# Half-width block-doubling inversion in the delta-rule stages: new stage order, operands, waits and copies for i, y, z and x

A Trainium2 kernel in raw Bass, reviewed for correctness before it was run.

## The reference

~~~python
import math
import jax, jax.numpy as jnp
from jax import lax
import numpy as np
D_MODEL = 1024
BATCH = 1
SEQ = 512
DEPTH = 1
CHUNK = 64
N_META = 16
LEAD_PAD = CHUNK - N_META
A_HEADS = 16
A_KV_HEADS = 4
A_GROUP = A_HEADS // A_KV_HEADS
A_HEAD_DIM = 64
WINDOW = 128
WINDOW_CHUNKS = WINDOW // CHUNK
G_HEADS = 8
G_DK = 128
G_DV = 128
CONV_K = 4
FFN_HIDDEN = -(-8 * D_MODEL // (3 * 256)) * 256
ALPHA = (2 * DEPTH) ** 0.25
BETA_INIT = (8 * DEPTH) ** -0.25
A_Q = A_HEADS * A_HEAD_DIM
A_KV = A_KV_HEADS * A_HEAD_DIM
G_QK = G_HEADS * G_DK
G_VW = G_HEADS * G_DV
SPLITS = (A_Q, A_KV, A_KV, G_QK, G_QK, G_VW, G_VW, G_HEADS, G_HEADS, D_MODEL, D_MODEL)
SPLIT_IDX = [int(i) for i in np.cumsum(SPLITS)[:-1]]
PROJ_WIDTH = int(sum(SPLITS))
CONV_CH = 2 * G_QK + G_VW
kernel_name = "hybrid_swa_sink_gdn_gated_merge_deepnorm"
def _layernorm(x, g, b, eps=1e-5):
    xf = x.astype(jnp.float32)
    mu = jnp.mean(xf, -1, keepdims=True)
    var = jnp.mean(jnp.square(xf - mu), -1, keepdims=True)
    return ((xf - mu) * lax.rsqrt(var + eps) * g.astype(jnp.float32) + b.astype(jnp.float32)).astype(x.dtype)
def _l2norm(x, eps=1e-6):
    return x * lax.rsqrt(jnp.sum(x * x, -1, keepdims=True) + eps)
def _causal_depthwise_conv(x, w):
    c = x.shape[-1]
    return lax.conv_general_dilated(
        x, w.astype(x.dtype)[:, None, :], window_strides=(1,), padding=[(CONV_K - 1, 0)],
        dimension_numbers=('NWC', 'WIO', 'NWC'), feature_group_count=c)
def _sliding_window_sink_attention(q, k, v, sinks):
    b, lp = q.shape[:2]
    nc = lp // CHUNK
    qc = q.reshape(b, nc, CHUNK, A_KV_HEADS, A_GROUP, A_HEAD_DIM)
    def window_keys(t):
        tc = t.reshape(b, nc, CHUNK, A_KV_HEADS, A_HEAD_DIM)
        meta = jnp.broadcast_to(t[:, None, LEAD_PAD:CHUNK], (b, nc, N_META, A_KV_HEADS, A_HEAD_DIM))
        prev = [jnp.pad(tc[:, :nc - s], ((0, 0), (s, 0), (0, 0), (0, 0), (0, 0)))
                for s in range(WINDOW_CHUNKS - 1, 0, -1)]
        return jnp.concatenate([meta] + prev + [tc], axis=2)
    kb = window_keys(k)
    vb = window_keys(v)
    cid = jnp.arange(nc)
    parts = ([jnp.ones((nc, N_META), bool)]
             + [jnp.broadcast_to((cid - s >= 1)[:, None], (nc, CHUNK)) for s in range(WINDOW_CHUNKS - 1, 0, -1)]
             + [jnp.broadcast_to((cid >= 1)[:, None], (nc, CHUNK))])
    key_ok = jnp.concatenate(parts, axis=1)
    scores = jnp.einsum('bcqhgd,bckhd->bhgcqk', qc, kb,
                        preferred_element_type=jnp.float32) * (A_HEAD_DIM ** -0.5)
    scores = jnp.where(key_ok[:, None, :], scores, -jnp.inf)
    sink = jnp.broadcast_to(
        sinks.astype(jnp.float32).reshape(A_KV_HEADS, A_GROUP)[None, :, :, None, None, None],
        scores.shape[:-1] + (1,))
    probs = jax.nn.softmax(jnp.concatenate([scores, sink], axis=-1), axis=-1)[..., :-1]
    out = jnp.einsum('bhgcqk,bckhd->bcqhgd', probs.astype(v.dtype), vb)
    return out.reshape(b, lp, A_Q)
def _chunked_gated_delta_rule(q, k, v, beta, log_a):
    b, lp, h, dk = q.shape
    dv = v.shape[-1]
    nc = lp // CHUNK
    def to_chunks(t):
        t = t.reshape((b, nc, CHUNK, h) + t.shape[3:])
        return jnp.moveaxis(t, 3, 1)
    qc, kc, vc = to_chunks(q), to_chunks(k), to_chunks(v)
    bc = to_chunks(beta)
    g = jnp.cumsum(to_chunks(log_a), axis=-1)
    idx = jnp.arange(CHUNK)
    incl = idx[:, None] >= idx[None, :]
    strict = idx[:, None] > idx[None, :]
    decay = jnp.exp(jnp.where(incl, g[..., :, None] - g[..., None, :], -jnp.inf))
    kb = kc * bc[..., None]
    lmat = jnp.where(strict, jnp.einsum('bhnid,bhnjd->bhnij', kb, kc) * decay, 0.0)
    amat = lmat + jnp.eye(CHUNK, dtype=jnp.float32)
    rhs = jnp.concatenate([vc * bc[..., None], kb * jnp.exp(g)[..., None]], axis=-1)
    sol = lax.linalg.triangular_solve(amat, rhs, left_side=True, lower=True, unit_diagonal=True)
    u, w = sol[..., :dv], sol[..., dv:]
    aqk = jnp.einsum('bhnid,bhnjd->bhnij', qc, kc) * decay
    q_dec = qc * jnp.exp(g)[..., None]
    k_dec = kc * jnp.exp(g[..., -1:] - g)[..., None]
    g_last = jnp.exp(g[..., -1])
    def step(s, xs):
        q_i, k_i, u_i, w_i, a_i, gl = xs
        v_new = u_i - jnp.einsum('bhcd,bhde->bhce', w_i, s)
        o = jnp.einsum('bhcd,bhde->bhce', q_i, s) + jnp.einsum('bhij,bhje->bhie', a_i, v_new)
        s = s * gl[..., None, None] + jnp.einsum('bhcd,bhce->bhde', k_i, v_new)
        return s, o
    xs = tuple(jnp.moveaxis(t, 2, 0) for t in (q_dec, k_dec, u, w, aqk, g_last))
    s0 = jnp.zeros((b, h, dk, dv), jnp.float32)
    _, o = lax.scan(step, s0, xs)
    o = jnp.moveaxis(jnp.moveaxis(o, 0, 2), 1, 3)
    return o.reshape(b, lp, h, dv)
def _gated_deltanet(q, k, v, z, beta_logit, a_logit, conv_w, a_log, dt_bias, norm_g, valid):
    b, lp = q.shape[:2]
    out_dtype = q.dtype
    vmask = valid[None, :, None]
    qkv = jnp.concatenate([q, k, v], axis=-1) * vmask.astype(q.dtype)
    qkv = jax.nn.silu(_causal_depthwise_conv(qkv, conv_w)).astype(jnp.float32)
    qf, kf, vf = jnp.split(qkv, [G_QK, 2 * G_QK], axis=-1)
    qf = _l2norm(qf.reshape(b, lp, G_HEADS, G_DK)) * (G_DK ** -0.5)
    kf = _l2norm(kf.reshape(b, lp, G_HEADS, G_DK))
    vf = vf.reshape(b, lp, G_HEADS, G_DV)
    m = vmask.astype(jnp.float32)
    beta = jax.nn.sigmoid(beta_logit.astype(jnp.float32)) * m
    log_a = -jnp.exp(a_log.astype(jnp.float32)) * jax.nn.softplus(
        a_logit.astype(jnp.float32) + dt_bias.astype(jnp.float32)) * m
    o = _chunked_gated_delta_rule(qf, kf, vf, beta, log_a)
    o = o * lax.rsqrt(jnp.mean(o * o, -1, keepdims=True) + 1e-6) * norm_g.astype(jnp.float32)
    o = o * jax.nn.silu(z.astype(jnp.float32).reshape(b, lp, G_HEADS, G_DV))
    return o.reshape(b, lp, G_VW).astype(out_dtype)
def _token_mixer(h, valid, w_in, b_in, sinks, conv_w, a_log, dt_bias, norm_g, w_branch_a, w_branch_b, w_out, b_out):
    b, lp, _ = h.shape
    proj = h @ w_in + b_in
    aq, ak, av, gq, gk, gv, gz, gb, ga, mga, mgb = jnp.split(proj, SPLIT_IDX, axis=-1)
    ya = _sliding_window_sink_attention(
        aq.reshape(b, lp, A_HEADS, A_HEAD_DIM), ak.reshape(b, lp, A_KV_HEADS, A_HEAD_DIM),
        av.reshape(b, lp, A_KV_HEADS, A_HEAD_DIM), sinks)
    yb = _gated_deltanet(gq, gk, gv, gz, gb, ga, conv_w, a_log, dt_bias, norm_g, valid)
    merged = jax.nn.sigmoid(mga) * (ya @ w_branch_a) + jax.nn.sigmoid(mgb) * (yb @ w_branch_b)
    return merged @ w_out + b_out
def _swiglu_ffn(h, w_ffn_in, w_ffn_out):
    gate, up = jnp.split(h @ w_ffn_in, [FFN_HIDDEN], axis=-1)
    return (jax.nn.silu(gate) * up) @ w_ffn_out
def setup_inputs(seed: int = 0) -> dict:
    key = jax.random.key(seed)
    ks = jax.random.split(key, 24)
    f32 = jnp.float32
    def nrm(k, shape, scale):
        return jax.random.normal(k, shape, f32) * scale
    dt = jnp.exp(jax.random.uniform(ks[9], (DEPTH, G_HEADS), f32, math.log(1e-3), math.log(1e-1)))
    return {
        'x': nrm(ks[0], (BATCH, SEQ, D_MODEL), 1.0),
        'meta': nrm(ks[1], (N_META, D_MODEL), 1.0),
        'ln_in_g': 1.0 + nrm(ks[2], (D_MODEL,), 0.02),
        'ln_in_b': nrm(ks[3], (D_MODEL,), 0.02),
        'w_in': nrm(ks[4], (DEPTH, D_MODEL, PROJ_WIDTH), D_MODEL ** -0.5),
        'b_in': nrm(ks[5], (DEPTH, PROJ_WIDTH), 0.02),
        'attn_sinks': nrm(ks[6], (DEPTH, A_HEADS), 1.0),
        'conv_w': nrm(ks[7], (DEPTH, CONV_K, CONV_CH), CONV_K ** -0.5),
        'a_log': jnp.log(jax.random.uniform(ks[8], (DEPTH, G_HEADS), f32, 1.0, 16.0)),
        'dt_bias': dt + jnp.log(-jnp.expm1(-dt)),
        'gdn_norm_g': 1.0 + nrm(ks[10], (DEPTH, G_DV), 0.02),
        'w_branch_a': nrm(ks[11], (DEPTH, A_Q, D_MODEL), BETA_INIT * A_Q ** -0.5),
        'w_branch_b': nrm(ks[12], (DEPTH, G_VW, D_MODEL), BETA_INIT * G_VW ** -0.5),
        'w_out': nrm(ks[13], (DEPTH, D_MODEL, D_MODEL), BETA_INIT * D_MODEL ** -0.5),
        'b_out': nrm(ks[14], (DEPTH, D_MODEL), 0.02),
        'ln1_g': 1.0 + nrm(ks[15], (DEPTH, D_MODEL), 0.02),
        'ln1_b': nrm(ks[16], (DEPTH, D_MODEL), 0.02),
        'w_ffn_in': nrm(ks[17], (DEPTH, D_MODEL, 2 * FFN_HIDDEN), D_MODEL ** -0.5),
        'w_ffn_out': nrm(ks[18], (DEPTH, FFN_HIDDEN, D_MODEL), BETA_INIT * FFN_HIDDEN ** -0.5),
        'ln2_g': 1.0 + nrm(ks[19], (DEPTH, D_MODEL), 0.02),
        'ln2_b': nrm(ks[20], (DEPTH, D_MODEL), 0.02),
    }
def reference(x, meta, ln_in_g, ln_in_b, w_in, b_in, attn_sinks, conv_w, a_log, dt_bias, gdn_norm_g,
              w_branch_a, w_branch_b, w_out, b_out, ln1_g, ln1_b, w_ffn_in, w_ffn_out, ln2_g, ln2_b):
    b = x.shape[0]
    lp = x.shape[1] + CHUNK
    lead = jnp.zeros((b, LEAD_PAD, D_MODEL), x.dtype)
    metas = jnp.broadcast_to(meta.astype(x.dtype)[None], (b, N_META, D_MODEL))
    h = jnp.concatenate([lead, metas, x], axis=1)
    valid = jnp.arange(lp) >= LEAD_PAD
    h = _layernorm(h, ln_in_g, ln_in_b)
    for l in range(DEPTH):
        mix = _token_mixer(h, valid, w_in[l], b_in[l], attn_sinks[l], conv_w[l], a_log[l], dt_bias[l],
                           gdn_norm_g[l], w_branch_a[l], w_branch_b[l], w_out[l], b_out[l])
        h = _layernorm(ALPHA * h + mix, ln1_g[l], ln1_b[l])
        h = _layernorm(ALPHA * h + _swiglu_ffn(h, w_ffn_in[l], w_ffn_out[l]), ln2_g[l], ln2_b[l])
    return h[:, CHUNK:]
_drawn_inputs = setup_inputs
def setup_inputs(seed=0):
    import zlib
    import numpy as np
    out = dict(_drawn_inputs(seed))
    spreads = {}
    factors = {'meta': 4.492,
     'ln_in_b': 2.799,
     'b_in': 8.0,
     'attn_sinks': 200.0,
     'gdn_norm_g': 27.684,
     'b_out': 3.285,
     'ln1_g': 2.746,
     'ln1_b': 2.758,
     'ln2_g': 22.744,
     'ln2_b': 23.696,
     'w_branch_a': 5.884}
    for name, (base, spread) in spreads.items():
        noise = np.random.default_rng([zlib.crc32(name.encode()), seed]).standard_normal(out[name].shape)
        drawn = base * np.exp(spread * noise) if base else spread * noise
        out[name] = __import__('jax').numpy.asarray(drawn.astype(out[name].dtype))
    for name, factor in factors.items():
        out[name] = (out[name] * factor).astype(out[name].dtype)
    return out
~~~

## The kernel before

This version passed the check below.

Parts that the change does not touch are left out, as marked.

~~~python
from contextlib import ExitStack
import numpy as np
import concourse.bass as bass
from concourse import mybir
F32 = mybir.dt.float32
F32R = mybir.dt.float32r
ALU = mybir.AluOpType
ACT = mybir.ActivationFunctionType
AX_X = mybir.AxisListType.X
P = 128
D = 1024
KT = D // P
SEQ = 512
META = 16
NT = META + SEQ
HALF = NT // 2
TT = SEQ // P
ATT_CHUNK = 64
NAC = SEQ // ATT_CHUNK
WIN = 2 * ATT_CHUNK
A_HEADS, A_KV, DH = 16, 4, 64
GH, DK = 8, 128
CONV_K = 4
FFN = -(-8 * D // (3 * 256)) * 256
FT = FFN // P
ALPHA = 2.0 ** 0.25
NORMS = TT + 1
LATE = 3
RING = 3
B_GDN = 0
B_BA = 3 * GH
B_Z = B_BA + 1
B_SIDE = B_Z + GH
SIDE_AKV = 4
SIDE_AQ = SIDE_AKV + KT
SIDE = SIDE_AQ + 2 * KT
B_BB = B_SIDE + SIDE
B_BA2 = B_BB + KT
B_OUT = B_BA2 + KT
B_F1 = B_OUT + KT
B_F2 = B_F1 + 2 * FT
NBLOCKS = B_F2 + FT
C_IDENT, C_INCL, C_GT, C_ONES, C_LEVEL = 0, 1, 2, 3, 4
LEVELS = 7
NCONST = C_LEVEL + LEVELS
COL_BIAS = 0
NBIAS = B_BB
COL_CONV = NBIAS
COL_NORM = COL_CONV + 3 * GH * CONV_K
COL_SINK = COL_NORM + 1
NCOLS = COL_SINK + 8
R_LNIN, R_BOUT, R_LN1, R_LN2, NROWS = 0, 2, 3, 5, 7
S_BIAS, S_ALOG, S_DT, NSHORT = 0, 16, 24, 32
LN_EPS, NORM_EPS = 1e-5, 1e-6
def chunk_of(n):
    return (0, META) if n == 0 else (META + P * (n - 1), P)
INPUT_TILES = [0, 1, TT, *range(2, TT)]
def token_span(i):
    t = INPUT_TILES[i]
    return (0, META) if t == TT else (META + P * t, P)
def on_vector(i):
    return i == 1 or i >= 4 and i % 2 == 0
def levels_of(n):
    return META.bit_length() - 1 if n == 0 else LEVELS
def bank_uses():
    use, count = {}, [0] * 8
# ... lines 67 to 72 left out
    add(5, "decays")
    for stage, n, g in delta_order():
        add(4 + g + 2 * WHICH_BANK[stage[0]], stage, n, g)
    for j in range(4):
        add(4 + j, "values", j)
# ... lines 78 to 81 left out
            add(1 + 2 * (a // 2 % 2), "pv", a // 2)
    for t in range(TT):
        add(4 + t, "out", 0, t)
    for t in range(TT):
        add(t, "out", 1, t)
    for t in range(TT):
        add(4 + 2 * (t % 2), "h1T", t)
    for half in range(2):
        for t in range(TT):
            add(t + 4 * (1 - half), "ffn", half, t)
    return use
def filled_before(use, key):
    bank, count = use[key]
    return count - sum(1 for k, (b, c) in use.items()
                       if b == bank and c < count and k[0] in ("out", "ffn") and k[2] == TT - 1)
WHICH_BANK = {"k": 0, "q": 1, "v": 0, "d": 1, "g": 0, "w": 1, "i": 0, "y": 1, "z": 0, "x": 1,
              "s": 0, "p": 1, "r": 0, "o": 1, "t": 0, "f": 1}
OUTPUTS_AFTER = "y2"
def delta_order():
    order = []
    for n in range(TT + 1):
        stages = ["k"] + ["q"] * (n > 0) + ["v", "d", "g"] + ["w"] * (n > 0) + ["i"]
        last = levels_of(n) - 1
        for level in range(1, last + 1):
            stages += [f"y{level}", f"z{level}"] + [f"x{level}"] * (level < last)
        stages += ["s"] * (n > 0) + ["p"] + ["r", "o"] * (n > 0) + ["t"] * (n < TT)
        for stage in stages:
            order += [(stage, n, g) for g in range(2)]
            if stage == OUTPUTS_AFTER and n > 1:
                order += [("f", n - 1, g) for g in range(2)]
    return order + [("f", TT, g) for g in range(2)]
BEHIND = {("t", 1): 18, ("d", 1): 10, ("w", 1): 5, ("i", 0): 8, ("i", 1): 8}
TAIL_BLOCKS = 2
HEAD_BLOCKS = 4
ATT_LAG = 3
def plan():
    todo = [("block", b) for b in range(B_SIDE)]
    todo.insert(B_Z + 2, ("logits",))
    todo.insert(B_Z + 6, ("decays",))
    side = [(b, k) for b in range(B_SIDE, B_BB) for k in range(KT)]
    def step(side, count):
        for _ in range(min(count, len(side))):
            b, k = side.pop(0)
            todo.append(("side", b, k))
            if k == KT - 1:
                todo.append(("sideend", b))
    order = delta_order()
    spread = len(side) - TAIL_BLOCKS * KT
    shares = np.cumsum([0] + [BEHIND.get((stage, g), 2) for stage, n, g in order])
    for m, (stage, n, g) in enumerate(order):
        if (stage, n, g) == ("f", TT, 0):
            step(side, len(side) - KT)
        todo.append(("delta", stage, n, g))
        step(side, int(spread * shares[m + 1] // shares[-1] - spread * shares[m] // shares[-1]))
    step(side, len(side))
    todo.append(("reload",))
# ... lines 138 to 145 left out
NUNITS = NAC * 4
def unit(a):
    return a // 4, a // 2 % 2, a % 2
def build(nc, x, meta, wstream, consts, cols, rows, short, out):
    with ExitStack() as ctx:
# ... lines 151 to 162 left out
        def sem(name):
            return ctx.enter_context(nc.semaphore(name))
        KB = 1024
        BASE = 2 * KB
# ... lines 167 to 201 left out
        RINGS = BASE + 10 * KB
# ... lines 203 to 206 left out
        H = RINGS + 36 * KB
        h = sb("h", [P, TT, D], H)
        HT = H + 16 * KB
# ... lines 210 to 235 left out
        U = at_work("U", [P, 2, 4, P])
        UL = [at_work(f"UL{i}", [P, 2, 4, P]) for i in range(2)]
        AT = at_work("AT", [P, 2, 4, P])
        XT = at_work("XT", [P, 2, 4, P])
        X = at_work("X", [P, 2, 4, P])
        Y = at_work("Y", [P, 2, 4, P])
# ... lines 242 to 272 left out
        ps = ctx.enter_context(nc.psum_tensor("ps", [P, 8, 512], F32))
        k_windows = nc.dram_tensor("k_windows", (P, 2, NAC, META + WIN), F32).ap()
        v_rows = nc.dram_tensor("v_rows", (P, 2, NT), F32).ap()
        q_rows = nc.dram_tensor("q_rows", (P, NAC, KT, ATT_CHUNK), F32).ap()
        gates = nc.dram_tensor("gates", (2 * KT, P, SEQ), F32).ap()
# ... lines 278 to 329 left out
        hid_hi = sem("hid_hi")
        hid_lo = sem("hid_lo")
        out_stored = sem("out_stored")
        steps = plan()
        use = bank_uses()
        def levels_before(n):
            return sum(levels_of(m) for m in range(n))
        def tile_index(b):
            return b if b < B_OUT else b - KT
        def slot_of(b):
            return tile_index(b) % 2, tile_index(b) // 2
        def wait_free(eng, *key):
            bank, before = use[key]
            if before:
                eng.wait_ge(taken[bank], before)
        def wait_filled(eng, *key):
            eng.wait_ge(filled[use[key][0]], filled_before(use, key) + 1)
        def wait_taken(eng, *key):
            bank, before = use[key]
            eng.wait_ge(taken[bank], before + 1)
        def heads(t, g, c, w):
            return t[:c, g, :, :w]
        def bank4(key, c, w):
            return ps[:c, use[key][0], :].rearrange("p (h t) -> p h t", h=4)[:, :, :w]
        def over_heads(i, c):
            return cst[:c, i, :c].unsqueeze(1).to_broadcast([c, 4, c])
        def per_head(t, c, w):
            return t.unsqueeze(2).to_broadcast([c, 4, w])
        def norm_tile(i):
            if i <= TT:
                t = INPUT_TILES[i]
                if t == TT:
                    return xin[:META, i, :], hmeta[:, :], META, lnrow
                return xin[:, i, :], h[:, t, :], P, lnrow
            if i <= 2 * TT:
                t = i - TT - 1
                return h[:, t, :], h[:, t, :], P, orow[:, 1:3, :]
            t = i - 2 * TT - 1
            return res[:, t, :], res[:, t, :], P, frow
        def normed_before(i):
            return sum(on_vector(m) == on_vector(i) for m in range(i))
        def wait_normed(eng, i):
            eng.wait_ge(normed_by_vector if on_vector(i) else normed_by_pool, normed_before(i) + 1)
        def stored_before(j):
            return sum(16 * (4 if i < 2 else 1) for i in range(j % 3, min(j, SIDE), 3))
        def window_of(c):
            return META + ATT_CHUNK * max(c - 1, 0), ATT_CHUNK if c == 0 else WIN
        def pair_view(bank):
            return ps[:, bank:bank + 2, :].rearrange("p b (k t) -> p (b k) t", t=P)
        block = ctx.enter_context(nc.Block())
        @block.sync
        def _(sp):
            def load_x(i):
                t = INPUT_TILES[i]
                src = x[P * t:P * (t + 1), :] if t < TT else meta
                sp.dma_start(xin[:src.shape[0], i, :], src).then_inc(x_landed[i], 16)
            for i in range(3):
# ... lines 387 to 410 left out
        def _(pe):
            ident = cst[:, C_IDENT, :]
            def tile_step(b, k, inh, inl, first):
# ... lines 414 to 426 left out
                if k == KT - 1:
                    mm.then_inc(w_used, 1)
            def tile_part(b, part, ks, inh, inl, n, bank, col0):
                slot, before = slot_of(b)
# ... lines 431 to 439 left out
                if part == 1 and ks[-1] == KT - 1:
                    mm.then_inc(w_used, 1)
            def projection_step(b, k):
                narrow = b > B_BA and not B_SIDE <= b < B_SIDE + SIDE_AKV
                tile_step(b, k, hTh, hTl, META if narrow else 0)
            def branch_step(b, k):
# ... lines 446 to 451 left out
                if b < B_BA2:
                    tile_step(b, k, yh, yl, META)
                else:
                    tile_step(b, k, yah, yal, 0)
            def turn_tile(i, key, src, c):
# ... lines 457 to 459 left out
                for k in range(KT):
                    mm = nc.tensor.transpose(ps[:, bank + k // 4, (k % 4) * P:(k % 4) * P + c],
                                             src[:, k * P:(k + 1) * P], ident[:c, :c])
                mm.then_inc(filled[bank], 1)
            def turn_logits():
                slot, before = slot_of(B_BA)
                pe.wait_ge(freed[slot], before + 1)
                for n in range(TT + 1):
                    t0 = chunk_of(n)[0]
                    mm = nc.tensor.transpose(ps[:, 4, n * 16:n * 16 + 16], ba_cols[:, t0:t0 + P], ident[:16, :16])
                mm.then_inc(filled[4], 1)
            def decays():
                pe.wait_ge(const_landed, 3 * 16)
                pe.wait_ge(prep, 4)
                for n in range(TT + 1):
                    c = chunk_of(n)[1]
                    for m, mat in enumerate((C_INCL, C_GT, C_ONES)):
                        at = (3 * n + m) * GH
                        mm = nc.tensor.matmul(ps[:, 5, at:at + GH], cst[:c, mat, :], la[:c, n, :],
                                              start=(n == 0 and m == 0), stop=(n == TT and m == 2),
                                              skip_group_check=True)
                mm.then_inc(filled[5], 1)
            def delta(stage, n, g):
                t0, c = chunk_of(n)
                key = (stage, n, g)
                bank = use[key][0]
                last = levels_of(n) - 1
                if key == ("k", 0, 0):
                    pe.wait_ge(silu_done, 3 * GH)
                wait_free(pe, *key)
                toks = slice(t0, t0 + c)
                kind, level = stage[0], int(stage[1:] or 0)
                if kind == "d":
                    pe.wait_ge(tri_ready, 2 * n + g + 1)
                    nc.tensor.matmul(bank4(key, c, c), cst[:c, C_GT, :c], heads(tri_la, g, c, c),
                                     start=True, stop=True).then_inc(filled[bank], 1)
                    return
                if kind == "i":
                    pe.wait_ge(xt_ready[g], n + 1)
                elif kind == "y":
                    pe.wait_ge(level_ready[g], levels_before(n) + level + 1)
                    wait_taken(pe, "i" if level == 1 else f"x{level - 1}", n, g)
                elif kind == "z":
                    wait_taken(pe, f"y{level}", n, g)
                elif kind == "x":
                    wait_taken(pe, f"z{level}", n, g)
                elif kind == "s" or kind == "r":
                    wait_taken(pe, "t", n - 1, g)
                elif kind == "p":
                    wait_taken(pe, f"z{last}", n, g)
                    if n:
                        pe.wait_ge(r_ready[g], n)
                    else:
                        wait_taken(pe, "v", n, g)
                elif kind == "o":
                    wait_taken(pe, "p", n, g)
                    wait_taken(pe, "w", n, g)
                elif kind == "t":
                    pe.wait_ge(vdec_ready[g], n + 1)
                    wait_taken(pe, "k", n, g)
                elif kind == "f":
                    pe.wait_ge(o_ready[g], n)
                for j in range(4):
                    head = 4 * g + j
                    wide = ps[:c, bank, j * P:(j + 1) * P]
                    square = ps[:c, bank, j * P:j * P + c]
                    full = ps[:, bank, j * P:(j + 1) * P]
                    if kind in "kqv":
                        mm = nc.tensor.transpose(wide, {"k": kr, "q": qr, "v": vr}[kind][:, head, toks], ident)
                    elif kind in "ix":
                        mm = nc.tensor.transpose(square, XT[:c, g, j, :c], ident[:c, :c])
                    elif kind == "f":
                        mm = nc.tensor.transpose(full, oraw[:, g, j, :], ident)
                    else:
                        dst, lhs, rhs = {
                            "g": (square, kr[:, head, toks], kr[:, head, toks]),
                            "w": (square, kr[:, head, toks], qr[:, head, toks]),
                            "y": (square, UL[level % 2][:c, g, j, :c], X[:c, g, j, :c]),
                            "z": (square, Y[:c, g, j, :c], XT[:c, g, j, :c]),
                            "s": (wide, kr[:, head, toks], state[:, head, :]),
                            "p": (wide, XT[:c, g, j, :c], vtok[:c, g, j, :]),
                            "r": (wide, qr[:, head, toks], state[:, head, :]),
                            "o": (wide, AT[:c, g, j, :c], vnew[:c, g, j, :]),
                            "t": (full, ktok[:c, g, j, :], vdec[:c, g, j, :]),
                        }[kind]
                        mm = nc.tensor.matmul(dst, lhs, rhs, start=True, stop=True)
                mm.then_inc(filled[bank], 1)
            def values():
                pe.wait_ge(av_loaded, 16)
                for j in range(4):
                    wait_free(pe, "values", j)
                    for m in range(4):
                        pr, w = divmod(4 * j + m, NAC)
                        rows_ = META if w == NAC - 1 else WIN
                        t0 = 0 if w == NAC - 1 else META + ATT_CHUNK * w
                        mm = nc.tensor.transpose(ps[:rows_, 4 + j, m * P:(m + 1) * P],
                                                 avT[:, pr, t0:t0 + rows_], ident)
                    mm.then_inc(filled[4 + j], 1)
            def scores(a):
                c, pr, e = unit(a)
                w = window_of(c)[1]
                if a == 0:
                    pe.wait_ge(kq_loaded, (1 + NAC // 2) * 16)
                wait_free(pe, "scores", a)
                part = slice(DH * e, DH * (e + 1))
                for ip in range(2):
                    q = aqT[part, c, 4 * pr + 2 * ip:4 * pr + 2 * ip + 2, :].rearrange("p i t -> p (i t)")
                    at = ip * (META + WIN)
                    bank = 4 + a % 2
                    mm = nc.tensor.matmul(ps[:, bank, at:at + META + w], q, kwin[part, pr, c, 0:META + w],
                                          start=(ip == 0), stop=(ip == 1), skip_group_check=True)
                mm.then_inc(filled[bank], 1)
            def turn_probs(a):
                w = window_of(unit(a)[0])[1]
# ... lines 574 to 576 left out
                for ip in range(2):
                    nc.tensor.transpose(ps[:w, bank, ip * P:(ip + 1) * P], prob[:, s, ip, META:META + w], ident)
                    mm = nc.tensor.transpose(ps[:META, bank, (2 + ip) * P:(3 + ip) * P], prob[:, s, ip, 0:META], ident)
                mm.then_inc(filled[bank], 1)
            def weighted_values(a):
                c, pr, e = unit(a)
# ... lines 583 to 594 left out
                if e:
                    mm.then_inc(filled[bank], 1)
            def output_blocks(first, name, half, blocks, acth, actl, act_ready):
                early = blocks - (LATE if half else 0)
                order = [(kb, t) for kb in range(early) for t in range(TT)]
                order += [(kb, t) for t in range(TT) for kb in range(early, blocks)]
                for kb, t in order:
# ... lines 602 to 617 left out
                    if t == TT - 1:
                        mm.then_inc(w_used, 1)
                    elif kb == blocks - 1:
                        mm.then_inc(filled[bank], 1)
            pe.wait_ge(ident_landed, 16)
            def turn_input(i):
# ... lines 624 to 693 left out
        def _(act):
# ... lines 695 to 699 left out
            def split_hi(b):
# ... lines 701 to 703 left out
                if b >= RING:
                    act.wait_ge(w_used, b - RING + 1)
                nc.scalar.activation(whi[:, b % RING, :], wst[:, b % RING, :], ACT.Copy).then_inc(w_hi, 1)
            def scale_tile(i):
                _, dst, c, _ = norm_tile(i)
# ... lines 709 to 712 left out
            def hi_of_tile(key, dst, at, c):
                wait_filled(act, *key)
                src = pair_view(use[key][0])[:, :, :c]
                nc.scalar.activation(dst[:, :, at:at + c], src, ACT.Copy).then_inc(hT_hi, 1)
            def projection(b):
                slot, before = slot_of(b)
# ... lines 719 to 727 left out
                elif b == B_BA:
                    dst = ba_cols[:, :].rearrange("p (j t) -> p j t", j=2)
                    nc.scalar.activation(dst, wide[:16], ACT.Copy).then_inc(freed[slot], 1)
                else:
                    nc.scalar.activation(sz[:, b - B_Z, :], narrow, ACT.Silu, bias=bias).then_inc(freed[slot], 1)
            def silu_of_conv(b):
# ... lines 734 to 742 left out
            def decays():
                wait_filled(act, "decays")
                src = ps[:, 5, 0:3 * GH * (TT + 1)].rearrange("p (n m h) -> p n m h", m=3, h=GH)
                nc.scalar.activation(eg[:], src, ACT.Exp).then_inc(taken[5], 1)
            def delta(stage, n, g):
                c = chunk_of(n)[1]
                key = (stage, n, g)
                bank = use[key][0]
                kind = stage[0]
                if kind == "k":
                    wait_filled(act, *key)
                    nc.scalar.activation(heads(ktok, g, c, P), bank4(key, c, P), ACT.Copy)
                    if n > 1:
                        act.wait_ge(oss_ready[g], n - 1)
                    nc.scalar.activation(heads(ksq, g, c, P), bank4(key, c, P), ACT.Square).then_inc(taken[bank], 1)
                elif kind == "q":
                    wait_filled(act, *key)
                    nc.scalar.activation(heads(qsq, g, c, P), bank4(key, c, P), ACT.Square).then_inc(taken[bank], 1)
                elif kind == "d":
                    wait_filled(act, *key)
                    if n > 2:
                        act.wait_ge(yl_ready[g], n - 2)
                    nc.scalar.activation(heads(dec, g, c, c), bank4(key, c, c), ACT.Exp).then_inc(taken[bank], 1)
                elif kind in "ixy":
                    wait_filled(act, *key)
                    dst = Y if kind == "y" else X
                    nc.scalar.activation(heads(dst, g, c, c), bank4(key, c, c), ACT.Copy).then_inc(taken[bank], 1)
                elif kind == "f":
                    wait_taken(act, *key)
                    t0 = chunk_of(n)[0]
                    nc.scalar.activation(yh[:, 4 * g:4 * g + 4, t0:t0 + P], youT[:, g], ACT.Copy).then_inc(yh_ready[g], 1)
            def store_side(j):
                if j < SIDE_AQ:
                    slot, before = slot_of(B_SIDE + j)
                    act.wait_ge(freed[slot], before + 1)
                else:
                    act.wait_ge(side_ready, j - SIDE_AQ + 1)
                src, stored = side[:, j % 3, :], side_stored[j % 3]
                frames = src[:, META:]
                if j < 2:
                    behind = frames[:, 0:SEQ - ATT_CHUNK].rearrange("p (c t) -> p c t", t=ATT_CHUNK)
                    own_ = frames[:, ATT_CHUNK:].rearrange("p (c t) -> p c t", t=ATT_CHUNK)
                    to = k_windows[:, j]
                    act.dma_start(to[:, :, 0:META],
                                  src[:, 0:META].unsqueeze(1).to_broadcast([P, NAC, META])).then_inc(stored, 16)
                    act.dma_start(to[:, 0, META:], frames[:, 0:WIN]).then_inc(stored, 16)
                    act.dma_start(to[:, 1:, META:META + ATT_CHUNK], behind).then_inc(stored, 16)
                    act.dma_start(to[:, 1:, META + ATT_CHUNK:], own_).then_inc(stored, 16)
                elif j < SIDE_AKV:
                    act.dma_start(v_rows[:, j - 2, :], src).then_inc(stored, 16)
                elif j < SIDE_AQ:
                    chunks = src[:, 0:SEQ].rearrange("p (c t) -> p c t", t=ATT_CHUNK)
                    act.dma_start(q_rows[:, :, j - SIDE_AKV, :], chunks).then_inc(stored, 16)
                else:
                    act.dma_start(gates[j - SIDE_AQ], src[:, 0:SEQ]).then_inc(stored, 16)
            def side_tile(b):
# ... lines 799 to 807 left out
                elif j < SIDE_AQ:
                    ins = nc.scalar.activation(side[:, j % 3, 0:SEQ], ps[:, 2 * slot, :], ACT.Identity,
                                               bias=col[:, COL_BIAS + b:COL_BIAS + b + 1])
                else:
                    ins = nc.scalar.activation(side[:, j % 3, 0:SEQ], ps[:, 2 * slot, :], ACT.Tanh, scale=0.5,
                                               bias=halfcol[:, COL_BIAS + b:COL_BIAS + b + 1])
# ... lines 814 to 831 left out
            def values():
                for j in range(4):
# ... lines 834 to 838 left out
                    if w0:
                        ins = nc.scalar.activation(vmeta[:, pr, :], ps[:META, 4 + j, 3 * P:4 * P], ACT.Copy)
                    ins.then_inc(taken[4 + j], 1)
            def attention(a):
                b = a - ATT_LAG
                if 0 <= b < NUNITS:
# ... lines 845 to 848 left out
                    nc.scalar.activation(pT[:w, b % 2], src[:w, 0:2], ACT.Copy)
                    nc.scalar.activation(pTm[:, b % 2], src[:META, 2:4], ACT.Copy).then_inc(taken[bank], 1)
                if a < NUNITS:
                    w = META + window_of(unit(a)[0])[1]
# ... lines 853 to 861 left out
                    act.wait_ge(sink_ready, a + 1)
                    nc.scalar.activation(sink_exp[:, s, :], sink_arg[:, s, :], ACT.Exp).then_inc(taken[4 + s], 1)
                b = a - ATT_LAG - 1
                if 0 <= b < NUNITS and b % 2:
# ... lines 866 to 869 left out
                    nc.scalar.activation(yah[:, 4 * pr:4 * pr + 4, ATT_CHUNK * c:ATT_CHUNK * (c + 1)], src,
                                         ACT.Copy).then_inc(ya_hi, 1)
            def next_gate(m):
                if m + 2 < 2 * KT:
# ... lines 874 to 876 left out
            def merged_hi(m):
                act.wait_ge(merged_ready, m + 1)
                nc.scalar.activation(mgh[:, m, :], merged[:, m, :], ACT.Copy).then_inc(mg_hi, 1)
            scale_tile(0)
            scale_tile(2)
# ... lines 882 to 933 left out
            for f in range(FT):
# ... lines 935 to 941 left out
                act.wait_ge(freed[up], upbefore + 1)
                nc.scalar.activation(hidh[:, f, :], hid[:, f % 2, :], ACT.Copy).then_inc(hid_hi, 1)
                if f == 0:
                    act.dma_start(frow[:], rows[R_LN2:R_LN2 + 2, :].partition_broadcast(P)).then_inc(rows_landed, 16)
# ... lines 946 to 950 left out
        def _(dve):
# ... lines 952 to 956 left out
            def tell(ins, semaphore, value):
                ins.then_inc(semaphore, 1)
                dve.wait_ge(semaphore, value)
            def take(ins, *key):
                bank, before = use[key]
                tell(ins, taken[bank], before + 1)
# ... lines 963 to 985 left out
            def lo_of_tile(key, hi, lo, at, c, n):
# ... lines 987 to 990 left out
                bank, before = use[key]
                ins.then_inc(taken[bank], 1)
                dve.wait_ge(taken[bank], before + 1)
            def convolve(b):
                slot, before = slot_of(b)
# ... lines 996 to 1027 left out
            def delta(stage, n, g):
                t0, c = chunk_of(n)
                key = (stage, n, g)
                kind = stage[0]
                hs = slice(4 * g, 4 * g + 4)
                tt = nc.vector.tensor_tensor
                if kind == "k":
                    if n > 1:
                        scale_output(n - 1, g)
                    step_la = per_head(la[:c, n, hs], c, c)
                    tell(tt(heads(tri_la, g, c, c), over_heads(C_INCL, c), step_la, ALU.mult), tri_ready, 2 * n + g + 1)
                    wait_taken(dve, *key)
                    step(nc.vector.tensor_reduce(kss[:c, g, :], heads(ksq, g, c, P), AX_X, ALU.add))
                    tell(nc.vector.tensor_scalar(kss[:c, g, :], kss[:c, g, :], NORM_EPS, None, ALU.add),
                         kss_ready[g], n + 1)
                    step(nc.vector.reciprocal(rk2[:c, g, :], kss[:c, g, :]))
                    step(tt(rho[:c, g, :], rk2[:c, g, :], beta[:c, n, hs], ALU.mult))
                elif kind == "q":
                    wait_taken(dve, *key)
                    step(nc.vector.tensor_reduce(qss[:c, g, :], heads(qsq, g, c, P), AX_X, ALU.add))
                    tell(nc.vector.tensor_scalar(qss[:c, g, :], qss[:c, g, :], NORM_EPS, None, ALU.add),
                         qss_ready[g], n)
                elif kind == "v":
                    wait_filled(dve, *key)
                    dve.wait_ge(knorm_ready[g], n + 1)
                    take(tt(heads(vtok, g, c, P), bank4(key, c, P), per_head(knorm[:c, g, :], c, P), ALU.mult), *key)
                elif kind == "g":
                    wait_filled(dve, *key)
                    take(tt(heads(U, g, c, c), bank4(key, c, c), heads(dec, g, c, c), ALU.mult), *key)
                    step(tt(heads(U, g, c, c), heads(U, g, c, c), per_head(rho[:c, g, :], c, c), ALU.mult))
                    mask_level(n, g, c, 0)
                    tell(tt(heads(XT, g, c, c), over_heads(C_IDENT, c), heads(UL[0], g, c, c), ALU.subtract),
                         xt_ready[g], n + 1)
                elif kind == "w":
                    wait_filled(dve, *key)
                    take(tt(heads(AT, g, c, c), bank4(key, c, c), heads(dec, g, c, c), ALU.mult), *key)
                elif kind == "d":
                    wait_taken(dve, *key)
                    step(tt(heads(dec, g, c, c), heads(dec, g, c, c), over_heads(C_INCL, c), ALU.mult))
                elif kind == "i":
                    mask_level(n, g, c, 1)
                elif kind == "y":
                    if int(stage[1:]) + 1 < levels_of(n):
                        mask_level(n, g, c, int(stage[1:]) + 1)
                elif kind == "z":
                    wait_filled(dve, *key)
                    take(tt(heads(XT, g, c, c), heads(XT, g, c, c), bank4(key, c, c), ALU.subtract), *key)
                elif kind == "s":
                    wait_filled(dve, *key)
                    take(tt(heads(Y, g, c, P), bank4(key, c, P), per_head(neg_eg[:c, n, hs], c, P), ALU.mult), *key)
                    tell(tt(heads(vtok, g, c, P), heads(vtok, g, c, P), heads(Y, g, c, P), ALU.add), r_ready[g], n)
                elif kind == "p":
                    wait_filled(dve, *key)
                    take(tt(heads(vnew, g, c, P), bank4(key, c, P), per_head(rho[:c, g, :], c, P), ALU.mult), *key)
                elif kind == "r":
                    wait_filled(dve, *key)
                    take(tt(heads(oraw, g, c, P), bank4(key, c, P), per_head(eg[:c, n, 0, hs], c, P), ALU.mult), *key)
                elif kind == "o":
                    wait_filled(dve, *key)
                    take(tt(heads(oraw, g, c, P), heads(oraw, g, c, P), bank4(key, c, P), ALU.add), *key)
                    dve.wait_ge(rq_ready[g], n)
                    step(nc.vector.tensor_scalar(rq[:, g, :], rq[:, g, :], DK ** -0.5, None, ALU.mult))
                    step(tt(rq2[:, g, :], rq[:, g, :], rq[:, g, :], ALU.mult))
                    step(tt(osq[:, g], oraw[:, g], oraw[:, g], ALU.mult))
                    step(nc.vector.tensor_reduce(oss[:, g, :], osq[:, g], AX_X, ALU.add))
                    step(nc.vector.scalar_tensor_tensor(out=oss[:, g, :], in0=oss[:, g, :], scalar=1.0 / DK,
                                                        in1=rq2[:, g, :], op0=ALU.mult, op1=ALU.mult))
                    tell(nc.vector.tensor_scalar(oss[:, g, :], oss[:, g, :], NORM_EPS, None, ALU.add), oss_ready[g], n)
                    if n == TT:
                        scale_output(n, g)
                elif kind == "t":
                    s = state[:, hs, :]
                    if n:
                        step(tt(s, s, per_head(eg[:, n, 2, hs], P, P), ALU.mult))
                    wait_filled(dve, *key)
                    if n:
                        take(tt(s, s, bank4(key, P, P), ALU.add), *key)
                    else:
                        take(nc.vector.tensor_copy(s, bank4(key, P, P)), *key)
                elif kind == "f":
                    wait_filled(dve, *key)
                    gated = sz[:, hs, t0 - META:t0 - META + P]
                    take(nc.vector.scalar_tensor_tensor(out=youT[:, g], in0=bank4(key, P, P),
                                                        scalar=col[:, COL_NORM:COL_NORM + 1], in1=gated,
                                                        op0=ALU.mult, op1=ALU.mult), *key)
            def mask_level(n, g, c, level):
                tell(nc.vector.tensor_tensor(heads(UL[level % 2], g, c, c), heads(U, g, c, c),
                                             over_heads(C_LEVEL + level, c), ALU.mult),
                     level_ready[g], levels_before(n) + level + 1)
            def scale_output(n, g):
                dve.wait_ge(onorm_ready[g], n)
# ... lines 1119 to 1271 left out
        def _(pool):
            def split_lo(b):
# ... lines 1274 to 1279 left out
                nc.gpsimd.tensor_tensor(wlo[:, s, :], wst[:, s, :], whi[:, s, :].bitcast(F32),
                                        ALU.subtract).then_inc(w_lo, 1)
            def power(dst, src, exponent, semaphore, wait, value):
                pool.wait_ge(wait, value)
# ... lines 1284 to 1288 left out
            def add_offset(i):
                _, dst, c, rows_ = norm_tile(i)
                pool.wait_ge(scaled, normed_before(i) + 1)
                nc.gpsimd.tensor_tensor(dst, dst, rows_[:c, 1, :], ALU.add).then_inc(normed_by_pool, 1)
            def delta(stage, n, g):
                c = chunk_of(n)[1]
                kind = stage[0]
# ... lines 1296 to 1302 left out
                elif kind == "p" and n < TT:
                    wait_taken(pool, stage, n, g)
                    tt(heads(vdec, g, c, P), heads(vnew, g, c, P), per_head(eg[:c, n, 1, hs], c, P),
                       ALU.mult).then_inc(vdec_ready[g], 1)
                elif kind == "o":
                    power(onorm[small], oss[small], minus_half[:c, 0:4], onorm_ready[g], oss_ready[g], n)
                elif kind == "f":
                    t0 = chunk_of(n)[0]
                    pool.wait_ge(yh_ready[g], n)
                    at = (slice(None), hs, slice(t0, t0 + P))
                    tt(yl[at], youT[:, g], yh[at].bitcast(F32), ALU.subtract).then_inc(yl_ready[g], 1)
            def normalise_probs(a):
                if 0 <= a < NUNITS:
# ... lines 1316 to 1338 left out
            for what, *at in steps:
                if what in ("block", "sideend"):
                    b = at[0]
                    split_lo(b + RING)
                    if b >= B_BA2:
                        m = b - B_BA2
                        pool.wait_ge(mg_hi, m + 1)
                        nc.gpsimd.tensor_tensor(mgl[:, m, :], merged[:, m, :], mgh[:, m, :].bitcast(F32),
                                                ALU.subtract).then_inc(mg_lo, 1)
                elif what == "delta":
                    delta(*at)
# ... lines 1350 to 1357 left out
            for f in range(FT):
# ... lines 1359 to 1362 left out
                nc.gpsimd.tensor_tensor(hidl[:, f, :], hid[:, f % 2, :], hidh[:, f, :].bitcast(F32),
                                        ALU.subtract).then_inc(hid_lo, 1)
            for b in range(B_F2, NBLOCKS - RING):
                split_lo(b + RING)
# ... lines 1367 to 1416 left out
def kernel(**inputs):
# ... lines 1418 to 1421 left out
    args = [nc.dram_tensor(f"in_{k}", v.shape, F32, kind="ExternalInput").ap() for k, v in arrays.items()]
    result = nc.dram_tensor("out_0", (SEQ, D), F32, kind="ExternalOutput").ap()
# ... lines 1424 to 1427 left out
~~~

## The change

The triangular inverse of each chunk is built by block doubling, and at every level only the even column blocks of the correction are non-zero. The change computes just those columns, so the y and z products and the y copy are half as wide. The lower-triangular `X` is now updated in place by the z stage, and `XT` is refreshed from it by a transpose. That transpose moves behind the next level's y product to take it off the critical path, and the last level updates only the upper-right block of `XT`.

~~~diff
--- before.py
+++ after.py
@@ -102,9 +102,9 @@
     for n in range(TT + 1):
         stages = ["k"] + ["q"] * (n > 0) + ["v", "d", "g"] + ["w"] * (n > 0) + ["i"]
         last = levels_of(n) - 1
         for level in range(1, last + 1):
-            stages += [f"y{level}", f"z{level}"] + [f"x{level}"] * (level < last)
+            stages += [f"y{level}"] + [f"x{level - 1}"] * (level > 1) + [f"z{level}"]
         stages += ["s"] * (n > 0) + ["p"] + ["r", "o"] * (n > 0) + ["t"] * (n < TT)
         for stage in stages:
             order += [(stage, n, g) for g in range(2)]
             if stage == OUTPUTS_AFTER and n > 1:
@@ -350,8 +350,10 @@
         def heads(t, g, c, w):
             return t[:c, g, :, :w]
         def bank4(key, c, w):
             return ps[:c, use[key][0], :].rearrange("p (h t) -> p h t", h=4)[:, :, :w]
+        def even(t, level):
+            return t.rearrange("p (b two s) -> p b two s", two=2, s=1 << level)[:, :, 0]
         def over_heads(i, c):
             return cst[:c, i, :c].unsqueeze(1).to_broadcast([c, 4, c])
         def per_head(t, c, w):
             return t.unsqueeze(2).to_broadcast([c, 4, w])
@@ -497,9 +499,9 @@
                 if kind == "i":
                     pe.wait_ge(xt_ready[g], n + 1)
                 elif kind == "y":
                     pe.wait_ge(level_ready[g], levels_before(n) + level + 1)
-                    wait_taken(pe, "i" if level == 1 else f"x{level - 1}", n, g)
+                    wait_taken(pe, "i" if level == 1 else f"z{level - 1}", n, g)
                 elif kind == "z":
                     wait_taken(pe, f"y{level}", n, g)
                 elif kind == "x":
                     wait_taken(pe, f"z{level}", n, g)
@@ -522,21 +524,25 @@
                 for j in range(4):
                     head = 4 * g + j
                     wide = ps[:c, bank, j * P:(j + 1) * P]
                     square = ps[:c, bank, j * P:j * P + c]
+                    h2 = c // 2
+                    left = square[:, 0:h2]
                     full = ps[:, bank, j * P:(j + 1) * P]
                     if kind in "kqv":
                         mm = nc.tensor.transpose(wide, {"k": kr, "q": qr, "v": vr}[kind][:, head, toks], ident)
                     elif kind in "ix":
-                        mm = nc.tensor.transpose(square, XT[:c, g, j, :c], ident[:c, :c])
+                        src = (XT if kind == "i" else X)[:c, g, j, :c]
+                        mm = nc.tensor.transpose(square, src, ident[:c, :c])
                     elif kind == "f":
                         mm = nc.tensor.transpose(full, oraw[:, g, j, :], ident)
                     else:
                         dst, lhs, rhs = {
                             "g": (square, kr[:, head, toks], kr[:, head, toks]),
                             "w": (square, kr[:, head, toks], qr[:, head, toks]),
-                            "y": (square, UL[level % 2][:c, g, j, :c], X[:c, g, j, :c]),
-                            "z": (square, Y[:c, g, j, :c], XT[:c, g, j, :c]),
+                            "y": (left, UL[level % 2][:c, g, j, :c], even(X[:c, g, j, :c], level)),
+                            "z": (left, XT[:c, g, j, :c], Y[:c, g, j, :h2]) if level < last else
+                                 (left[:h2], Y[:c, g, j, :h2], XT[:c, g, j, h2:c]),
                             "s": (wide, kr[:, head, toks], state[:, head, :]),
                             "p": (wide, XT[:c, g, j, :c], vtok[:c, g, j, :]),
                             "r": (wide, qr[:, head, toks], state[:, head, :]),
                             "o": (wide, AT[:c, g, j, :c], vnew[:c, g, j, :]),
@@ -764,10 +770,11 @@
                         act.wait_ge(yl_ready[g], n - 2)
                     nc.scalar.activation(heads(dec, g, c, c), bank4(key, c, c), ACT.Exp).then_inc(taken[bank], 1)
                 elif kind in "ixy":
                     wait_filled(act, *key)
-                    dst = Y if kind == "y" else X
-                    nc.scalar.activation(heads(dst, g, c, c), bank4(key, c, c), ACT.Copy).then_inc(taken[bank], 1)
+                    dst = {"i": X, "x": XT, "y": Y}[kind]
+                    w = c // 2 if kind == "y" else c
+                    nc.scalar.activation(heads(dst, g, c, w), bank4(key, c, w), ACT.Copy).then_inc(taken[bank], 1)
                 elif kind == "f":
                     wait_taken(act, *key)
                     t0 = chunk_of(n)[0]
                     nc.scalar.activation(yh[:, 4 * g:4 * g + 4, t0:t0 + P], youT[:, g], ACT.Copy).then_inc(yh_ready[g], 1)
@@ -1070,9 +1077,16 @@
                     if int(stage[1:]) + 1 < levels_of(n):
                         mask_level(n, g, c, int(stage[1:]) + 1)
                 elif kind == "z":
                     wait_filled(dve, *key)
-                    take(tt(heads(XT, g, c, c), heads(XT, g, c, c), bank4(key, c, c), ALU.subtract), *key)
+                    level, h2 = int(stage[1:]), c // 2
+                    if level < levels_of(n) - 1:
+                        size = 1 << level
+                        old = heads(X, g, c, c).rearrange("p h (b two s) -> p h b two s", two=2, s=size)[:, :, :, 0]
+                        new = bank4(key, c, h2).rearrange("p h (b s) -> p h b s", s=size)
+                    else:
+                        old, new = XT[:h2, g, :, h2:c], bank4(key, h2, h2)
+                    take(tt(old, old, new, ALU.subtract), *key)
                 elif kind == "s":
                     wait_filled(dve, *key)
                     take(tt(heads(Y, g, c, P), bank4(key, c, P), per_head(neg_eg[:c, n, hs], c, P), ALU.mult), *key)
                     tell(tt(heads(vtok, g, c, P), heads(vtok, g, c, P), heads(Y, g, c, P), ALU.add), r_ready[g], n)
~~~

## The check

The check is the build for the chip, then a run in the instruction-level simulator with its race detector on. The run must end, and the outputs must be finite and agree with the reference within bounds. The ways it can end:

A. it passes
B. a data race: two accesses to the same memory (SBUF, PSUM or DRAM) that nothing orders, a PSUM bank conflict among them
C. a semaphore race: a wait that different increments can meet, or an increment or clear that is not ordered with a wait and can change what the wait sees
D. deadlock or hang: instructions wait on each other for ever, whether the build finds the cycle, the simulator stops, or the run times out
E. NaN or inf turns up in an output or on the way
F. wrong values: finite, but they differ from the reference by more than the check allows
G. a read of memory that was never written or still holds another tile's data, or an access out of bounds
H. the build refuses the kernel: no space, an operand or instruction that the hardware rules do not allow, or a check of the builder such as low-precision accumulation
I. the chip stops the program with an error

## The review, before the run

**Algebra.** `UL[level]` holds the upper-right blocks, so `UL^T X` has non-zeros only in odd rows and even column blocks.
- y gives `UL^T X[:, even]`, packed into `h2` columns.
- z below the last level gives `XT^T Y = X UL^T X[:, even]`, which DVE subtracts from the even blocks of `X`.
- The last z gives `Y^T XT[:, h2:c]`, which is exactly the block taken from `XT[:h2, g, :, h2:c]`.

This is right for c=16 (levels 0 to 3) and c=128 (levels 0 to 6), provided `XT` is the transpose of the current `X`.

**`XT`, the riskiest buffer.** It used to be updated by DVE in z. Now ACT writes it in stage x (`dst = {"i": X, "x": XT, "y": Y}[kind]`). It is read by PE in the next z, as `XT[:c, g, j, :c]` or `XT[:c, g, j, h2:c]`, and by DVE in the last z.

The new order is y2, x1, z2, y3, x2, z3, and so on. Before z{level}, PE performs two waits:
- `wait_free` on bank 4+g, whose previous use is z{level-1} (or i).
- `wait_taken(pe, f"y{level}", n, g)` on bank 6+g.

Stages y and x share bank 6+g, and y{level} comes before x{level-1} in it. Take n=0, g=0 and let b be the count on bank 6 before this chunk. The takes are then d=b+1, y1=b+2, y2=b+3, x1=b+4. z2 waits for `taken[6] >= b+3`. PE already met that value in `wait_free` before the x1 transpose, so the wait holds nothing. The ACT copy that writes `XT` raises the count to b+4, and nothing before z2 asks for b+4.

The g interleaving does not close this. x1 for g=1 waits for y2 of g=1, which ACT finishes before x1 of g=0. The first wait on the x1 take is y3's `wait_free`, after z2. About one side-projection step falls between two such items, and its waits concern older blocks.

PE program order does not help either, because the engine that writes `XT` is ACT. The Trainium skill's "Trainium Architecture — The Big Picture" says engines run in parallel and only semaphores order them. PE can therefore load `XT` while ACT overwrites it, at every level from 2 up in every chunk. z2 would use the level-0 inverse if it ran early.

In the last z, DVE waits only for `filled` from PE, so its read and write of `XT` are not ordered after ACT's copy from x{last-1} either. In the old order y{level} waited for x{level-1}, and z waited for that y. The new y waits for z{level-1}, which is correct for `X` but drops the link to x.

**`X`.** DVE writes it in z. y and x wait for z{level-1}. The next DVE write waits for `filled` of a z that PE issues after both reads. Safe.

**`Y`.** ACT writes `h2` columns, z reads `h2` columns after y's take, and s reuses it as scratch later. Safe.

**`UL` double buffer.** The mask for level+1 is written after DVE has seen z{level-1} filled, which follows the y{level-1} read. Safe.

**Bank counts and deadlock.** `bank_uses` walks the same `delta_order`, so PE, ACT and DVE agree on counts. Every wait points backwards in that order. No cycle found.

**PSUM.** Each product has `start=True, stop=True` and does not accumulate, so sharing a bank between heads is harmless. The readers take only the written region: `c` by `h2`, or `h2` by `h2` at the last level.

**Shapes.** `even` gives [c, b, s] with b·s = h2. The DVE update below the last level has three free dims on both sides. Operands start at partition 0. Build refusal looks unlikely.

**Numerics.** The same products are computed over fewer columns. No NaN source is visible.

**Least trusted place:** the z branch of PE's `delta`, which waits for y{level} but not for x{level-1}.

A 4%, B 88%, C 1%, D 1%, E 0.5%, F 3%, G 0.5%, H 2%, I 0%.

Forecast: B

## The result

The version failed with a data race.

~~~text
RaceCondition: Single-core race (core 0)
WRITE(XT_110) without proper synchronization with prior op READ(XT_110) which is PE instruction #1615, but this WRITE is only synchronized with PE instructions through #1604.
Prior Instruction I-1940 :  PE Matmult wait:S[taken6]>=5 out=[dt.float32@ps_set+2048:[[4096, 16], [1, 8]]] in=[dt.float32@Y_112_set:[[1024, 16], [1, 8]], dt.float32@XT_110_set:[[1024, 16], [1, 16]]] start_tensor_calc=True stop_tensor_calc=True tile_size=(32, 32) tile_position=(0, 0) 
Current Instruction I-7335 : ACT Activation wait:S[filled6]>=6 out=[dt.float32@XT_110_set:[[1024, 16], [128, 4], [1, 16]]] in=[dt.float32@ps_set+3072:[[4096, 16], [128, 4], [1, 16]], 0, 1, 0] func=ActivationFunctionType.Copy  update:S[taken6]++1
~~~

## The repair

A later version passed the same check. Against the failing version:

~~~diff
--- before.py
+++ after.py
@@ -88,19 +88,19 @@
         add(4 + 2 * (t % 2), "h1T", t)
     for half in range(2):
         for t in range(TT):
             add(t + 4 * (1 - half), "ffn", half, t)
     return use
 def filled_before(use, key):
     bank, count = use[key]
     return count - sum(1 for k, (b, c) in use.items()
                        if b == bank and c < count and k[0] in ("out", "ffn") and k[2] == TT - 1)
-WHICH_BANK = {"k": 0, "q": 1, "v": 0, "d": 1, "g": 0, "w": 1, "i": 0, "y": 1, "z": 0, "x": 1,
+WHICH_BANK = {"k": 0, "q": 1, "v": 0, "d": 1, "g": 0, "w": 1, "i": 0, "y": 1, "z": 0, "x": 0,
               "s": 0, "p": 1, "r": 0, "o": 1, "t": 0, "f": 1}
 OUTPUTS_AFTER = "y2"
 def delta_order():
     order = []
     for n in range(TT + 1):
         stages = ["k"] + ["q"] * (n > 0) + ["v", "d", "g"] + ["w"] * (n > 0) + ["i"]
         last = levels_of(n) - 1
         for level in range(1, last + 1):
             stages += [f"y{level}"] + [f"x{level - 1}"] * (level > 1) + [f"z{level}"]
@@ -497,18 +497,20 @@
                                      start=True, stop=True).then_inc(filled[bank], 1)
                     return
                 if kind == "i":
                     pe.wait_ge(xt_ready[g], n + 1)
                 elif kind == "y":
                     pe.wait_ge(level_ready[g], levels_before(n) + level + 1)
                     wait_taken(pe, "i" if level == 1 else f"z{level - 1}", n, g)
                 elif kind == "z":
                     wait_taken(pe, f"y{level}", n, g)
+                    if level > 1:
+                        wait_taken(pe, f"x{level - 1}", n, g)
                 elif kind == "x":
                     wait_taken(pe, f"z{level}", n, g)
                 elif kind == "s" or kind == "r":
                     wait_taken(pe, "t", n - 1, g)
                 elif kind == "p":
                     wait_taken(pe, f"z{last}", n, g)
                     if n:
                         pe.wait_ge(r_ready[g], n)
                     else:
~~~

## Which parts matter

Each of these was run through the same check:

- only the part of the repair at lines 97 to 97 (from `WHICH_BANK = {"k": 0, "q": 1, "v": 0, "d": 1, "g": 0, "w": 1, "i": 0, `) of the failing version: passed the check
- only the part of the repair at lines 506 to 506 (from `elif kind == "x":`) of the failing version: passed the check

## Why

**The fault.** The change made ACT the writer of `XT` between levels, through `dst = {"i": X, "x": XT, "y": Y}[kind]`. It also moved stage x behind the next y in `delta_order`: y2, x1, z2, y3, x2, z3.

Stage z on PE reads `XT`, but its own wait is only `wait_taken(pe, f"y{level}", n, g)`. The y stage used to wait for `x{level - 1}`; it now waits for `z{level - 1}`. That is enough for `X`, but no wait ahead of z covers the ACT copy into `XT`.

**Reading the message.**
- Both accesses have 16 partitions, so the chunk is n=0, where the last level is 3.
- ACT reads `ps_set+3072`. A bank is 512 fp32 wide, so this is bank 6, and g is 0.
- PE writes 16 partitions by 8 columns at `ps_set+2048`, which is bank 4, head j=0. Its inputs are `Y` at 16 by 8 and `XT` at 16 by 16.
- That is the z form below the last level. z3 would write only 8 partitions.

**The counts on bank 6.** Let b be the uses before this chunk. The uses here up to x2 are d, y1, y2, x1, y3, x2, and their takes bring `taken[6]` to b+1 through b+6.
- z2 waits for the y2 take, b+3. The message shows `taken6>=5`.
- The x1 copy waits for `filled[6]` of b+4. The message shows `filled6>=6`.
- Both give b=2, so the pair is z2 against the x1 copy. The uses behind b=2 are in lines left out.

PE had already asked for `taken[6] >= 5` in `wait_free` before the x1 transposes, so z2's wait on that value holds nothing. The x1 copy raises the count to 6, and the first later wait for 6 is y3's `wait_free`, which comes after z2.

In the other direction, the copy waits only for the x1 transposes, not for z2. The read and the write of `XT` are therefore unordered. The report calls the read the prior operation. A z2 that runs first uses the level-0 `XT` left by stage g.

Instruction #1604 is not printed. The last x1 transpose, which increments `filled[6]`, would fit it.

**The repair.** It has two parts, and each passed alone.
- The explicit wait, `if level > 1: wait_taken(pe, f"x{level - 1}", n, g)`. Alone, x is still in bank 6+g, so z2 waits for `taken[6] >= 6`, the increment that ACT's copy makes.
- The bank change, `"x": 0`. Stage x then uses bank 4+g, as z does. In `bank_uses`, x{level-1} stands directly before z{level} in that bank, so z's `wait_free` asks for the x take.

Both are real cures. Each makes PE wait on an increment attached to the ACT instruction that writes `XT`. Each also covers the last level: DVE's update of `XT[:h2, g, :, h2:c]` follows `filled` of z{last}, which then follows the copy. With both in place, the explicit wait asks for the value that `wait_free` has already asked for, so one of the two is redundant.

**Not settled.** The detector stopped at one pair. The later levels, the chunks of 128 and DVE's last update lack the same order by the code, but no report shows them. How far the values would have been off is not shown.

## On a chip

It could do harm on a chip too: PE could load `XT` before or during ACT's overwrite, and so build the chunk's inverse from a stale or mixed factor, without an error. This rests on the missing wait in the code and on the Trainium skill's "Trainium Architecture — The Big Picture", by which engines run in parallel and only semaphores order them; no chip run is shown.

## The review in hindsight

The review was right. The deciding step was to ask, for `XT`, which engine now writes it, and then to count bank 6 with a base b. It found that z2 waits for b+3, that `wait_free` before x1 had already asked for that, and that "nothing before z2 asks for b+4". With b=2, those are the 5 and the 6 behind the message.

It also saw that PE program order gives nothing when the writer is ACT, and that the old link from x to z ran through the y wait that the change redirected. The branch it trusted least is the one where the repair adds its explicit wait.

One small flaw does not touch the verdict: "About one side-projection step falls between two such items" was not worked out. By the printed constants it averages 208·2/712, about 0.6 of a step.

## What to carry to other kernels

When a change moves the write of a buffer to another engine or reorders stages, list every reader and every other writer of that buffer again and find the semaphore value that only the new writer's increment reaches. A wait on a shared bank counter proves the uses up to that count; a later use of the same bank is not covered, even if it was issued earlier than the reader. Redirecting one wait can break a buffer that was ordered only transitively through it. An explicit wait on the writer, or giving x the bank of z, where x then stands directly before z so that z's wait for the bank asks for the copy's increment, each passed here alone.
